# Two hybrid transformer blocks: delta-rule, latent attention, state-space, sliding-window and routed experts

A Trainium2 kernel in Tile, and a series of changes to it. Each change is traced through the code, then its result is given.

The kernel runs two transformer blocks over 256 tokens in phases, each opening its own SBUF pool `ph` and PSUM pool `ps`; most weights come from HBM through `fetch` into tag `raw`, and `parts` splits each into a rounded `whi` and a remainder `wlo`, so that `mm3` forms a product from three matmuls. TensorE writes the PSUM banks of tags `mm`, `sm` and `at`, ScalarE and VectorE evacuate them, and GpSimd takes a few elementwise products. In `block1` the string `PLAN1` gives the code order of the gated-delta groups (`G`), their projections (`P`), the latent (`L`), latent projections (`M`), attention (`A`) and output parts (`oa`, `ob`), spread over three priority streams. Semaphores are placed by Tile; a tile takes a slot of its tag at its first write and gives it back after its last reader, and tiles of one tag are first written in code order.

## The inputs

The reference program's inputs, by name, type and shape:

~~~text
x: float32 [1, 256, 1024]
norm_mix_g: float32 [1, 1024]
w_in: float32 [1, 1024, 6864]
conv_qkv_w: float32 [1, 4, 3072]
gdn_a_log: float32 [1, 8]
gdn_dt_bias: float32 [1, 8]
gdn_norm_g: float32 [1, 128]
mla_q_norm_g: float32 [1, 384]
w_uq: float32 [1, 384, 1536]
mla_kv_norm_g: float32 [1, 256]
w_ukv: float32 [1, 256, 2048]
w_o_gdn: float32 [1, 1024, 1024]
w_o_mla: float32 [1, 1024, 1024]
w_out: float32 [1, 1024, 1024]
norm_ffn_g: float32 [1, 1024]
w_up: float32 [1, 1024, 5632]
conv_ffn_w: float32 [1, 3, 5632]
w_down: float32 [1, 2816, 1024]
norm_final_g: float32 [1024]
positions_2: int32 [1, 256]
norm1_g_2: float32 [1, 1024]
w_in_2: float32 [1, 1024, 8736]
conv_w_2: float32 [1, 4, 3072]
conv_b_2: float32 [1, 3072]
dt_bias_2: float32 [1, 32]
a_log_2: float32 [1, 32]
d_skip_2: float32 [1, 32]
ssd_norm_g_2: float32 [1, 2048]
w_ssd_out_2: float32 [1, 2048, 1024]
q_norm_g_2: float32 [1, 64]
k_norm_g_2: float32 [1, 64]
sinks_2: float32 [1, 16]
w_attn_out_2: float32 [1, 1024, 1024]
w_out_2: float32 [1, 1024, 1024]
norm2_g_2: float32 [1, 1024]
w_router_group_2: float32 [1, 1024, 8]
b_router_group_2: float32 [1, 8]
w_router_expert_2: float32 [1, 8, 1024, 8]
b_router_expert_2: float32 [1, 8, 8]
w_gate_e_2: float32 [1, 64, 1024, 256]
w_up_e_2: float32 [1, 64, 1024, 256]
w_down_e_2: float32 [1, 64, 256, 1024]
~~~

## The kernel

This version passes the check below. Parts that the changes do not touch are left out, as marked.

~~~python
import math
from contextlib import ExitStack, contextmanager
import numpy as np
import concourse.bass as bass
import concourse.tile as tile
from concourse import mybir
from concourse._compat import with_exitstack
F = mybir.dt.float32
R = mybir.dt.float32r
I32 = mybir.dt.int32
AF = mybir.ActivationFunctionType
OP = mybir.AluOpType
AX = mybir.AxisListType
PSUM = bass.MemoryType.PSUM
EPS = 1e-6
BIG = -float(2.0 ** 100)
MAGIC = float(0x5F3759DF)
def _consts():
    p = np.arange(128)
    f32 = np.float32
    parts = {}
    parts["ident"] = np.eye(128, dtype=f32)
# ... lines 23 to 42 left out
    parts["invf"] = np.tile(invf[None, :], (128, 1))
    parts["iota"] = np.tile(np.arange(32, dtype=f32)[None, :], (128, 1))
# ... lines 45 to 47 left out
    parts["iota64"] = np.tile(np.arange(64, dtype=f32)[None, :], (128, 1))
    parts["sel"] = ((p[:, None] % 32 == np.arange(32)[None, :]) & (p[:, None] < 64)).astype(f32)
    parts["desc"] = np.tile((8 - np.arange(8, dtype=f32))[None, :], (128, 1))
    return parts
_C = _consts()
_SETS = {
# ... lines 54 to 57 left out
_CARR = {s: np.ascontiguousarray(np.concatenate([_C[k] for k in ks], axis=1)) for s, ks in _SETS.items()}
PLAN1 = "G0 P1 L0 M0 A0 M1 A1 P2 ob0 G1 M2 A2 ob1 M3 A3 oa0 P3 G2 ob2 gb0 gb1 gb2 gb3 ob3 oa1 G3 cb0 ga0 ga1 ga2 ga3 oa2 oa3"
def pair(t, j):
    return t[:, 2 * j:2 * j + 2, :].rearrange("p a b -> p (a b)")
class Kern:
    def __init__(self, ctx, tc, aps, dbg=None):
        self.ctx, self.tc, self.nc, self.a = ctx, tc, tc.nc, aps
        self.dbg = dbg or {}
        self.flip = 0
    def pools(self):
        tc, e = self.tc, self.ctx.enter_context
        self.cst = e(tc.tile_pool(name="cst", bufs=1))
        self.tp = e(tc.tile_pool(name="tp", bufs=1))
        self.wp = e(tc.tile_pool(name="wp", bufs=1))
    def phase(self, es, name, n512, banks):
        e, tc = es.enter_context, self.tc
        self.ph = e(tc.tile_pool(name=name, bufs=1))
        self.ps = e(tc.tile_pool(name=name + "ps", bufs=1, space=PSUM))
        self.n512, self.banks = n512, banks
    def streams(self, *names):
        at = self.tc.cur_priority
        self.rank = {n: at + 20000 * i for i, n in enumerate(names)}
        self.tc.cur_priority = at + 20000 * len(names)
    @contextmanager
    def on(self, name):
        tc = self.tc
        keep, tc.cur_priority = tc.cur_priority, self.rank[name]
        yield
        self.rank[name], tc.cur_priority = tc.cur_priority, keep
    def T(self, w, name, dt=F):
        if w > 256:
            return self.ph.tile([128, 512], dt, name=name, tag="t512", bufs=self.n512)[:, :w]
        c, b = next((c, b) for c, b in ((32, 26), (128, 5), (256, 4)) if w <= c)
        return self.tp.tile([128, c], dt, name=name, tag=f"t{c}", bufs=b)[:, :w]
    def G(self, tag, bufs, name=None, dt=F):
        return self.ph.tile([128, 512], dt, name=name or tag, tag=tag, bufs=bufs)[:, :]
    def U8(self, name, dt=F):
        return self.tp.tile([128, 8, 256], dt, name=name, tag="u8", bufs=7)
    def bank(self, name="sm"):
        return self.ps.tile([128, 512], F, name=name, tag=name, bufs=self.banks[name])
    def consts(self, key, pool):
        n = _CARR[key].shape[1]
        t = pool.tile([128, n], F, name=key)
        self.nc.sync.dma_start(t, self.a[key])
        at = 0
        for k in _SETS[key]:
            w = _C[k].shape[1]
            self.c[k] = t[:, at:at + w]
            at += w
    def dump(self, key, ap, sl=None):
        if key in self.dbg:
            d = self.dbg[key]
            self.nc.sync.dma_start(d if sl is None else sl(d), ap)
    def rsqrt(self, v, n, name="rs"):
        nc = self.nc
        y, t = self.T(n, name), self.T(n, name + "t")
        nc.vector.tensor_scalar(y.bitcast(I32), v.bitcast(I32), -0.5, MAGIC, op0=OP.mult, op1=OP.add)
        for _ in range(3):
            nc.vector.scalar_tensor_tensor(t, y, -0.5, y, op0=OP.mult, op1=OP.mult)
            nc.vector.tensor_tensor(t, t, v, op=OP.mult)
            nc.vector.scalar_tensor_tensor(y, t, 1.5, y, op0=OP.add, op1=OP.mult)
        return y
    def rstd(self, ssq, n, scale, eps=EPS, name="rs"):
        v = self.T(n, name + "v")
        self.nc.vector.tensor_scalar(v, ssq, scale, eps, op0=OP.mult, op1=OP.add)
        return self.rsqrt(v, n, name)
# ... lines 124 to 139 left out
    NRAW, NHL = 4, 3
    def fetch(self, src, a, b):
        n = a * b
        raw = self.wp.tile([128, 2048], F, name="raw", tag="raw", bufs=self.NRAW)
        raw = raw[:, :n].rearrange("p (a b) -> p a b", a=a)
        self.nc.sync.dma_start(raw, src)
        return raw
    def parts(self, w):
        nc = self.nc
        _, a, b = w.shape
        out = []
        for nm in ("whi", "wlo"):
            t = self.wp.tile([128, 1024], R, name=nm, tag=nm, bufs=self.NHL)
            out.append(t[:, :a * b].rearrange("p (a b) -> p a b", a=a))
        nc.scalar.activation(out[0], w, AF.Copy)
        nc.vector.tensor_tensor(out[1], w, out[0].bitcast(F), op=OP.subtract)
        return out
    def parts4(self, w):
        nc = self.nc
        _, a, b, c = w.shape
        out = []
        for nm in ("whi", "wlo"):
            t = self.wp.tile([128, 1024], R, name=nm, tag=nm, bufs=self.NHL)
            out.append(t[:, :a * b * c].rearrange("p (a b c) -> p a b c", a=a, b=b))
        nc.scalar.activation(out[0], w, AF.Copy)
        nc.vector.tensor_tensor(out[1], w, out[0].bitcast(F), op=OP.subtract)
        return [t.rearrange("p a b c -> p a (b c)") for t in out]
    def split(self, src, hi, lo, scale=None):
        nc = self.nc
        if scale is None:
            nc.scalar.activation(hi, src, AF.Copy)
            nc.vector.tensor_tensor(lo, src, hi.bitcast(F), op=OP.subtract)
        else:
            nc.scalar.activation(hi, src, AF.Copy, scale=scale)
            nc.vector.scalar_tensor_tensor(lo, src, scale, hi.bitcast(F), op0=OP.mult, op1=OP.subtract)
    def mm3(self, out, a, b, first, last):
        mm = self.nc.tensor.matmul
        mm(out, a[0], b[0], start=first, stop=False)
        mm(out, a[0], b[1], start=False, stop=False)
        mm(out, a[1], b[0], start=False, stop=last)
    def feat(self, out, w, x, m=128):
        nk = w[0].shape[1]
        for k in range(nk):
            self.mm3(out, (w[0][:, k, :], w[1][:, k, :]), (x[0][:, k, :], x[1][:, k, :]), k == 0, k == nk - 1)
    def feat2(self, w, x, name="mm"):
        p = self.bank(name)
        for j in range(2):
            self.feat(p[:, j * 256:j * 256 + 256], self.parts(w[:, :, j * 128:j * 128 + 128]), x)
        return p
    def setup(self):
        nc, a = self.nc, self.a
        self.c = {}
        self.consts("consts", self.cst)
        with self.tc.tile_pool(name="c0", bufs=1) as c0:
            self.consts("consts0", c0)
            def rcopy(key):
                t = self.cst.tile([128, self.c[key].shape[1]], R, name=key + "r")
                nc.scalar.activation(t, self.c[key], AF.Copy)
                return t
            self.identr, self.negtr, self.negcr, self.negpr, self.selr = (
                rcopy(k) for k in ("ident", "negt", "negc", "negp", "sel"))
        def rows(name, items):
            t = self.T(128, name)
            at, off = 0, {}
            for key, ap, n in items:
                nc.sync.dma_start(t[at:at + n, :], ap)
                off[key] = at
                at += n
            pt = self.bank()
            nc.tensor.transpose(pt[:, :at], t[:at, :], self.c["ident"][:at, :at])
            o = self.cst.tile([128, 128], F, name=name + "T")
            nc.vector.tensor_copy(o[:, :at], pt[:, :at])
            return {k: o[:, off[k]:off[k] + n] for k, _, n in items}
        r = lambda ap: ap.rearrange("a (n p) -> (a n) p", p=128)
        self.v = {}
        self.v |= rows("va", [("qkvw", a["conv_qkv_w"][0].rearrange("k (n p) -> (k n) p", p=128), 96),
                              ("g1", r(a["norm_mix_g"]), 8), ("gq", r(a["mla_q_norm_g"]), 3),
                              ("gkv", r(a["mla_kv_norm_g"]), 2), ("gdn", r(a["gdn_norm_g"]), 1)])
        fw = a["conv_ffn_w"][0].rearrange("k (n p) -> k n p", p=128)
        self.v |= rows("vb", [("fw0", fw[0], 44), ("fw1", fw[1], 44), ("gf", r(a["norm_ffn_g"]), 8),
                              ("g3", r(a["norm1_g_2"]), 8), ("g4", r(a["norm2_g_2"]), 8)])
        self.v |= rows("vc", [("fw2", fw[2], 44), ("gs", r(a["ssd_norm_g_2"]), 16)])
        self.v |= rows("vd", [("xw", a["conv_w_2"][0].rearrange("k (n p) -> (k n) p", p=128), 96),
                              ("xb", r(a["conv_b_2"]), 24)])
        half = [self.v["qkvw"], self.v["fw0"][:, :22], self.v["fw1"][:, :22], self.v["fw2"][:, :22],
                self.v["xw"], self.v["xb"], self.v["gdn"]]
        for h in half:
            nc.vector.tensor_scalar(h, h, 0.5, None, op0=OP.mult)
        def brow(key, n):
            t = self.cst.tile([128, n], F, name="b_" + key)
            s = a[key]
            nc.sync.dma_start(t, bass.AP(tensor=s.tensor, offset=s.offset, ap=[[0, 128], [1, n]]))
            return t
        self.b = {k: brow(k, n) for k, n in (
            ("gdn_a_log", 8), ("gdn_dt_bias", 8), ("a_log_2", 32), ("dt_bias_2", 32), ("d_skip_2", 32),
            ("sinks_2", 16), ("b_router_group_2", 8), ("b_router_expert_2", 64), ("q_norm_g_2", 64),
            ("k_norm_g_2", 64))}
    def load_x(self):
        x = self.U8("x").rearrange("p (t a) b -> p t (a b)", t=2)
        self.nc.sync.dma_start(x, self.a["x"][0].rearrange("(t p) d -> p t d", p=128))
        return x
    def load_x4(self):
        out = []
        for i in range(4):
            t = self.G("gd", self.NGD, "x4")
            self.nc.sync.dma_start(t, self.a["x"][0][(i // 2) * 128:(i // 2) * 128 + 128, (i % 2) * 512:(i % 2) * 512 + 512])
            out.append(t)
        return out
    def quarters(self, x):
        return x if isinstance(x, list) else [x[:, i // 2, (i % 2) * 512:(i % 2) * 512 + 512] for i in range(4)]
    def row_rstd(self, x, name):
        nc = self.nc
        q4, ssq = self.T(4, name + "q4"), self.T(2, name + "q")
        for i in range(4):
            junk = self.T(512, "junk")
            nc.scalar.activation(junk, self.quarters(x)[i], AF.Square, accum_out=q4[:, i:i + 1])
        nc.vector.tensor_tensor(ssq, q4[:, 0:4:2], q4[:, 1:4:2], op=OP.add)
        return self.rstd(ssq, 2, 1.0 / 1024, name=name)
    def norm_t(self, x, g, name):
        nc = self.nc
        rs = self.row_rstd(x, name)
        hi, lo = self.U8(name + "hi", R), self.U8(name + "lo", R)
        for half in range(2):
            xs = []
            for t in range(2):
                y = self.T(512, name + "x")
                nc.vector.tensor_scalar(y, self.quarters(x)[2 * t + half], rs[:, t:t + 1], None, op0=OP.mult)
                xs.append(y)
            for j in range(2):
                p = self.bank()
# ... lines 270 to 273 left out
                for d in range(2):
                    k = 4 * half + 2 * j + d
                    self.split(p[:, d * 256:d * 256 + 256], hi[:, k, :], lo[:, k, :], scale=g[:, k:k + 1])
        return hi, lo
    def conv2(self, p, out, taps, bias=None):
        nc = self.nc
        for i in range(2):
            o = slice(i * 256, i * 256 + 256)
            if bias is None:
                nc.scalar.activation(out[:, o], p[:, o], AF.Copy, scale=taps[i][0])
            else:
                nc.scalar.activation(out[:, o], p[:, o], AF.Identity, scale=taps[i][0], bias=bias[i])
        for i in range(2):
            for s, w in enumerate(taps[i][1:], 1):
                nc.vector.scalar_tensor_tensor(out[:, i * 256 + s:i * 256 + 256], p[:, i * 256:i * 256 + 256 - s], w,
                                               out[:, i * 256 + s:i * 256 + 256], op0=OP.mult, op1=OP.add)
    def silu_half(self, y, n, out=None):
        nc = self.nc
        t = self.T(n, "th")
        nc.scalar.activation(t, y, AF.Tanh)
        nc.vector.scalar_tensor_tensor(out if out is not None else y, t, 1.0, y, op0=OP.add, op1=OP.mult)
    def gdn_scalars(self, h):
        nc, a = self.nc, self.a
# ... lines 297 to 308 left out
        bt = self.gs.tile([128, 2, 8], F, name="beta")
        nc.scalar.activation(bt, ptv[:, :, 8:16], AF.Tanh, scale=0.5)
        nc.vector.tensor_scalar(bt, bt, 0.5, 0.5, op0=OP.mult, op1=OP.add)
        sp = self.softplus(x.rearrange("p t h -> p (t h)"), 16)
        ea = self.T(8, "ea")
        nc.scalar.activation(ea, self.b["gdn_a_log"], AF.Exp)
        gl = self.gs.tile([128, 2, 8], F, name="glog")
# ... lines 316 to 321 left out
        gc = self.gs.tile([128, 2, 8], F, name="gcum")
        ng = self.gs.tile([128, 2, 8], F, name="ngcum")
        eg = self.gs.tile([128, 2, 8], F, name="eg")
        kd = self.gs.tile([128, 2, 8], F, name="kd")
# ... lines 326 to 330 left out
        nc.scalar.activation(kd, kd, AF.Exp)
        self.gd = dict(beta=bt, glog=gl, ng=ng, eg=eg, kd=kd)
        self.dump("glog", gl)
        self.dump("beta", bt)
    def gdn_proj(self, h, g):
# ... lines 336 to 338 left out
        for i in range(4):
            p = self.feat2(self.fetch(win[:, :, i * 1024 + g * 256:i * 1024 + g * 256 + 256], 8, 256), h)
            y = self.G("pr", 8)
            if i < 3:
# ... lines 343 to 345 left out
                self.silu_half(y, 512)
            else:
                t = self.T(512, "th")
                nc.scalar.activation(t, p, AF.Tanh, scale=0.5)
                nc.vector.scalar_tensor_tensor(y, t, 1.0, p, op0=OP.add, op1=OP.mult)
            out.append(y)
        return out
    def gdn_group(self, g, proj):
        nc, c, mm = self.nc, self.c, self.nc.tensor.matmul
        qT, kT, vT, gate = proj
        U = range(4)
        sl = lambda u: slice(u * 128, u * 128 + 128)
        col = lambda t, u: t[:, u % 2, 2 * g + u // 2:2 * g + u // 2 + 1]
        gd = self.gd
        ident = c["ident"]
        def turned(src):
            p = self.bank()
            for u in U:
                nc.tensor.transpose(p[:, sl(u)], src[:, sl(u)], ident)
            return p
        pq = turned(qT)
        ssq = self.T(8, "ssq")
        u3 = lambda t: t.rearrange("p (u d) -> p u d", u=4)
        def squares(src, out):
            s = self.G("gd", self.NGD, "sq")
            nc.scalar.activation(s, src, AF.Square)
            nc.vector.tensor_reduce(out, u3(s), axis=AX.X, op=OP.add)
        squares(pq, ssq[:, 0:4])
        pk = turned(kT)
        squares(pk, ssq[:, 4:8])
        rs = self.rstd(ssq, 8, 1.0, name="grs")
        bc = self.T(4, "bc")
        gview = lambda t: t[:, :, 2 * g:2 * g + 2].rearrange("p t h -> p h t")
        v4 = lambda t: t.rearrange("p (h t) -> p h t", h=2)
        nc.vector.tensor_tensor(v4(bc), v4(rs[:, 4:8]), gview(gd["beta"]), op=OP.mult)
        fk = self.T(4, "fk")
        nc.vector.tensor_tensor(v4(fk)[:, :, 0:1], v4(rs[:, 4:8])[:, :, 0:1], gview(gd["kd"])[:, :, 0:1], op=OP.mult)
        nc.vector.tensor_tensor(v4(fk)[:, :, 1:2], v4(bc)[:, :, 1:2], gview(gd["eg"])[:, :, 1:2], op=OP.mult)
        kb = self.G("gd", self.NGD, "kb")
        kx = self.G("gd", self.NGD, "kx")
        vb = self.G("gd", self.NGD, "vb")
        bc4 = lambda t: t[:, :, None].to_broadcast([128, 4, 128])
        nc.vector.tensor_tensor(u3(kb), u3(pk), bc4(bc), op=OP.mult)
        nc.vector.tensor_tensor(u3(kx), u3(pk), bc4(fk), op=OP.mult)
        pv = turned(vT)
        for u in U:
            nc.scalar.activation(vb[:, sl(u)], pv[:, sl(u)], AF.Copy, scale=col(gd["beta"], u))
        pkb = turned(kb)
        kbT = self.G("gd", self.NGD, "kbT")
        nc.scalar.activation(kbT, pkb, AF.Copy)
        pd = self.bank()
        for u in U:
            mm(pd[:, sl(u)], col(gd["glog"], u).to_broadcast([128, 128]), c["tri"], start=u == 0, stop=False)
        mm(pd.rearrange("p (u d) -> p u d", u=4), self.identr, self.negtr[:, None, :].to_broadcast([128, 4, 128]),
           start=False, stop=True)
        dT = self.G("gd", self.NGD, "dT")
        for u in U:
            nc.scalar.activation(dT[:, sl(u)], pd[:, sl(u)], AF.Exp, bias=col(gd["ng"], u))
        nc.vector.tensor_tensor(u3(dT), u3(dT), bc4(rs[:, 4:8]), op=OP.mult)
        pkk = self.bank()
        for u in U:
            mm(pkk[:, sl(u)], kT[:, sl(u)], kbT[:, sl(u)], start=True, stop=True)
        lT = self.G("gd", self.NGD, "lT")
        nc.vector.tensor_tensor(lT, pkk, dT, op=OP.mult)
        pkq = self.bank()
        for u in U:
            mm(pkq[:, sl(u)], kT[:, sl(u)], qT[:, sl(u)], start=True, stop=True)
        aT = self.G("gd", self.NGD, "aT")
        nc.vector.tensor_tensor(aT, pkq, dT, op=OP.mult)
        m4 = lambda ap: ap[:, None, :].to_broadcast([128, 4, 128])
        lev = lambda i: m4(c["lev"][:, i * 128:i * 128 + 128])
        xT, x = self.G("gd", self.NGD, "xT"), self.G("gd", self.NGD, "xx")
        nc.vector.tensor_tensor(u3(xT), u3(lT), lev(0), op=OP.mult)
        nc.vector.tensor_tensor(u3(xT), m4(ident), u3(xT), op=OP.subtract)
        px = turned(xT)
        nc.scalar.activation(x, px, AF.Copy)
        for i in range(1, 7):
            mT = self.G("mT", 2)
            nc.gpsimd.tensor_tensor(u3(mT), u3(lT), lev(i), op=OP.mult)
            py = self.bank()
            for u in U:
                mm(py[:, sl(u)], mT[:, sl(u)], x[:, sl(u)], start=True, stop=True)
            y = self.G("gd", self.NGD, "yy")
            nc.scalar.activation(y, py, AF.Copy)
            p1 = self.bank()
            for u in U:
                mm(p1[:, sl(u)], y[:, sl(u)], xT[:, sl(u)], start=True, stop=True)
            if i < 6:
                p2 = self.bank()
                for u in U:
                    mm(p2[:, sl(u)], xT[:, sl(u)], y[:, sl(u)], start=True, stop=True)
                nc.vector.tensor_tensor(x, x, p2, op=OP.subtract)
            nc.vector.tensor_tensor(xT, xT, p1, op=OP.subtract)
        pu = self.bank()
        for u in U:
            mm(pu[:, sl(u)], xT[:, sl(u)], vb[:, sl(u)], start=True, stop=True)
        uu = self.G("gd", self.NGD, "uu")
        nc.scalar.activation(uu, pu, AF.Copy)
        pw = self.bank()
        for hh in range(2):
            u = 2 * hh + 1
            mm(pw[:, hh * 256:hh * 256 + 128], kx[:, sl(u)], xT[:, sl(u)], start=True, stop=True)
            mm(pw[:, hh * 256 + 128:hh * 256 + 256], kx[:, sl(u - 1)], uu[:, sl(u - 1)], start=True, stop=True)
        ws = self.G("gd", self.NGD, "ws")
        nc.scalar.activation(ws, pw, AF.Copy)
        wS = self.bank()
        for hh in range(2):
            w, s = ws[:, hh * 256:hh * 256 + 128], ws[:, hh * 256 + 128:hh * 256 + 256]
            u = 2 * hh + 1
            mm(wS[:, hh * 256:hh * 256 + 128], w, s, start=True, stop=True)
            mm(wS[:, hh * 256 + 128:hh * 256 + 256], qT[:, sl(u)], s, start=True, stop=True)
        wSv = wS.rearrange("p (h b d) -> p h b d", h=2, b=2)
        uv = uu.rearrange("p (h t d) -> p h t d", h=2, t=2)
        nc.vector.tensor_tensor(uv[:, :, 1, :], uv[:, :, 1, :], wSv[:, :, 0, :], op=OP.subtract)
        qs = self.G("gd", self.NGD, "qs")[:, :256]
        for hh in range(2):
            nc.scalar.activation(qs[:, hh * 128:hh * 128 + 128], wSv[:, hh, 1, :], AF.Copy,
                                 scale=col(gd["eg"], 2 * hh + 1))
        po = self.bank()
        for u in U:
            mm(po[:, sl(u)], aT[:, sl(u)], uu[:, sl(u)], start=True, stop=True)
        o = self.G("gd", self.NGD, "oo")
        ov = o.rearrange("p (h t d) -> p h t d", h=2, t=2)
        pov = po.rearrange("p (h t d) -> p h t d", h=2, t=2)
        nc.scalar.activation(ov[:, :, 0, :], pov[:, :, 0, :], AF.Copy)
        nc.vector.tensor_tensor(ov[:, :, 1, :], pov[:, :, 1, :], qs.rearrange("p (h d) -> p h d", h=2), op=OP.add)
        sq = self.T(4, "sq")
        nc.vector.tensor_scalar(sq, rs[:, 0:4], 128.0 ** -0.5, None, op0=OP.mult)
        oq = self.T(4, "oq")
        squares(o, oq)
        for _ in range(2):
            nc.vector.tensor_tensor(oq, oq, sq, op=OP.mult)
        ro = self.rstd(oq, 4, 1.0 / 128, name="ors")
        nc.vector.tensor_tensor(ro, ro, sq, op=OP.mult)
        on = self.G("gd", self.NGD, "on")
        nc.vector.tensor_tensor(u3(on), u3(o), bc4(ro), op=OP.mult)
        pt = turned(on)
        of = self.G("gd", self.NGD, "of")
        nc.vector.scalar_tensor_tensor(of, pt, self.v["gdn"], gate, op0=OP.mult, op1=OP.mult)
        out = [self.ph.tile([128, 512], R, name=n, tag="oa", bufs=2) for n in ("ofhi", "oflo")]
        self.split(of, *out)
        self.dump("o_a", of, lambda d: d[:, g * 512:g * 512 + 512])
        return out
    def attend(self, p, scale, sink=None, bank="sm"):
        nc = self.nc
        nm = self.T(2, "nm")
        nc.vector.tensor_reduce(nm[:, 0:1], p[:, 0:128], axis=AX.X, op=OP.max)
        nc.vector.tensor_reduce(nm[:, 1:2], p[:, 128:384], axis=AX.X, op=OP.max)
        if sink is not None:
            nc.vector.tensor_scalar(nm, nm, scale, sink, op0=OP.mult, op1=OP.max)
            nc.vector.tensor_scalar(nm, nm, -1.0, None, op0=OP.mult)
        else:
            nc.vector.tensor_scalar(nm, nm, -scale, None, op0=OP.mult)
        e = self.ph.tile([128, 384], F, name="pe", tag="pe", bufs=3)
        sm = self.T(2, "sm")
        nc.scalar.activation(e[:, 0:128], p[:, 0:128], AF.Exp, scale=scale, bias=nm[:, 0:1], accum_out=sm[:, 0:1])
        nc.scalar.activation(e[:, 128:384], p[:, 128:384], AF.Exp, scale=scale, bias=nm[:, 1:2],
                             accum_out=sm[:, 1:2])
        if sink is not None:
            es = self.T(2, "es")
            nc.scalar.activation(es, nm, AF.Exp, bias=sink)
            nc.vector.tensor_tensor(sm, sm, es, op=OP.add)
        nc.vector.reciprocal(sm, sm)
        nc.vector.tensor_scalar(e[:, 0:128], e[:, 0:128], sm[:, 0:1], None, op0=OP.mult)
        nc.vector.tensor_scalar(e[:, 128:384], e[:, 128:384], sm[:, 1:2], None, op0=OP.mult)
        pt = self.bank(bank)
        for i in range(3):
            nc.tensor.transpose(pt[:, i * 128:i * 128 + 128], e[:, i * 128:i * 128 + 128], self.c["ident"])
        eT = self.ph.tile([128, 384], F, name="pT", tag="pe", bufs=3)
        nc.scalar.activation(eT, pt[:, :384], AF.Copy)
        return eT
    def mla_latent(self, h):
# ... lines 518 to 520 left out
        for i in range(3):
            cols = 256 if i < 2 else 192
            w = self.fetch(win[:, :, 4112 + i * 256:4112 + i * 256 + cols], 8, cols)
            y = self.T(512, "lat")
            if i < 2:
                nc.scalar.activation(y, self.feat2(w, h), AF.Copy)
            else:
# ... lines 528 to 532 left out
                nc.vector.tensor_copy(kp[0:64, :], p[0:64, 256:512])
                nc.vector.tensor_copy(kp[64:128, :], p[0:64, 256:512])
                self.kpe = self.ml.tile([128, 256], F, name="kpe")
                self.rope1(kp, self.kpe)
            raw.append(y)
        at = lambda i: raw[i // 2][:, (i % 2) * 256:(i % 2) * 256 + 256]
        pn = self.bank()
        for i in range(5):
            sq = self.T(256, "lsq")
            nc.scalar.activation(sq, at(i), AF.Square)
            o = pn[:, 0:256] if i < 3 else pn[:, 256:512]
            nc.tensor.matmul(o, c["ones"], sq, start=i in (0, 3), stop=i in (2, 4))
        rs = []
        for i, n in enumerate((384, 256)):
            v = self.T(256, "lv")
            nc.vector.tensor_scalar(v, pn[:, i * 256:i * 256 + 256], 1.0 / n, EPS, op0=OP.mult, op1=OP.add)
            rs.append(self.rsqrt(v, 256, "lrs"))
        a8 = self.U8("lata", R)
        b2 = self.ml.tile([128, 2, 256], R, name="latb")
        hi = [a8[:, i, :] for i in range(5)]
        lo = [a8[:, 5 + i, :] for i in range(3)] + [b2[:, i, :] for i in range(2)]
        for i in range(5):
            g = self.v["gq"][:, i:i + 1] if i < 3 else self.v["gkv"][:, i - 3:i - 2]
            r = rs[0 if i < 3 else 1]
            nc.vector.scalar_tensor_tensor(at(i), at(i), g, r, op0=OP.mult, op1=OP.mult)
            self.split(at(i), hi[i], lo[i])
        self.latq = a8[:, 0:3, :], a8[:, 5:8, :]
        self.latkv = a8[:, 3:5, :], b2
    def rope1(self, x, out, bank="sm"):
        nc = self.nc
        p = self.bank(bank)
        nc.tensor.matmul(p[:, :256], self.c["perm"], x, start=True, stop=True)
        t = self.T(256, "rp")
        nc.vector.tensor_tensor(t, p[:, :256], self.c["sin"], op=OP.mult)
        nc.vector.tensor_tensor(out, x, self.c["cos"], op=OP.mult)
        nc.vector.tensor_tensor(out, out, t, op=OP.add)
    def mla_proj(self, g):
        nc = self.nc
        xq, xkv = self.latq, self.latkv
        tile = lambda n, w: self.ph.tile([128, 512], F, name=n, tag="aq", bufs=self.NAQ)[:, :w]
# ... lines 573 to 601 left out
    def mla_attn(self, g, qn, qpe, kn, vv):
        nc, mm = self.nc, self.nc.tensor.matmul
        out = [self.ph.tile([128, 512], R, name=n, tag="ob", bufs=2) for n in ("obhi", "oblo")]
        for hh in range(2):
            ps = self.bank("at")
            q0, q1 = slice(hh * 256, hh * 256 + 128), slice(hh * 256 + 128, hh * 256 + 256)
            ka = slice(hh * 256, hh * 256 + 256)
# ... lines 609 to 614 left out
            mm(ps[:, 256:384], self.identr, self.negcr, start=False, stop=True)
            eT = self.attend(ps, 192.0 ** -0.5, bank="at")
            po = self.bank("at")
            mm(po[:, 0:256], vv[:, hh * 128:hh * 128 + 128], eT[:, 0:256], start=True, stop=False)
            mm(po[:, 128:256], vv[:, 256 + hh * 128:256 + hh * 128 + 128], eT[:, 256:384], start=False, stop=True)
# ... lines 620 to 625 left out
    def gate(self, h, wbr, c0, dst, js=range(4)):
        for j in js:
            p = self.feat2(self.fetch(wbr[:, :, c0 + j * 256:c0 + j * 256 + 256], 8, 256), h)
            self.nc.scalar.activation(pair(dst, j), p, AF.Tanh, scale=0.5)
    def out_part(self, w, g, o, acc):
        raw = self.fetch(w[:, 2 * g:2 * g + 2, :], 2, 1024)
# ... lines 632 to 645 left out
    def gated(self, t, y, j, add=None):
        nc = self.nc
        nc.vector.scalar_tensor_tensor(pair(y, j), pair(t, j), 1.0, pair(y, j), op0=OP.add, op1=OP.mult)
        if add is not None:
            nc.vector.tensor_tensor(pair(y, j), pair(y, j), pair(add, j), op=OP.add)
# ... lines 651 to 662 left out
    def branch(self, h, wbr, c0, w, x, nk, j):
        nc = self.nc
        t = self.T(512, "mt")
        nc.scalar.activation(t, self.feat2(self.fetch(wbr[:, :, c0 + j * 256:c0 + j * 256 + 256], 8, 256), h),
                             AF.Tanh, scale=0.5)
        py = self.bank("mm")
        ws = [self.fetch(w[:, k0:k0 + 8, j * 256:j * 256 + 256], 8, 256) for k0 in range(0, nk, 8)]
        for i in range(2):
            for k0 in range(0, nk, 8):
                wt = self.parts(ws[k0 // 8][:, :, i * 128:i * 128 + 128])
                for k in range(8):
                    K = k0 + k
# ... lines 675 to 677 left out
    def merge_first(self, h, wbr, first):
        acc = self.U8("acc")
        for j in range(4):
            t, py = self.branch(h, wbr, *first, j)
            self.nc.vector.scalar_tensor_tensor(acc[:, 2 * j:2 * j + 2, :].rearrange("p a b -> p (a b)"), t, 1.0, py,
                                                op0=OP.add, op1=OP.mult)
        return acc
    def merge(self, x, h, wbr, acc, second, wout):
# ... lines 686 to 688 left out
        for j in range(4):
            if callable(second):
                t = second(j)
            else:
                t, py = self.branch(h, wbr, *second, j)
                nc.vector.scalar_tensor_tensor(t, t, 1.0, py, op0=OP.add, op1=OP.mult)
# ... lines 695 to 703 left out
    def accum(self):
        return [self.bank(n) for n in (("at", "at", "sm", "sm") if "at" in self.banks else ("sm",) * 4)]
    def accum_mm(self, out, m, w, first, last):
        for k in range(2):
            wt = self.parts(w[:, k:k + 1, :])
            for t in range(2):
                s = slice(k * 256 + t * 128, k * 256 + t * 128 + 128)
                for n in range(2):
                    c = slice(n * 512, n * 512 + 512)
                    self.mm3(out[2 * t + n], (m[0][:, s], m[1][:, s]), (wt[0][:, 0, c], wt[1][:, 0, c]),
                             first and k == 0, last and k == 1)
    def accum_add(self, x, out, scale):
        for i in range(4):
            xv = x[:, i // 2, (i % 2) * 512:(i % 2) * 512 + 512]
            self.nc.vector.scalar_tensor_tensor(xv, out[i], scale, xv, op0=OP.mult, op1=OP.add)
    def block1(self):
        tc, a = self.tc, self.a
        wt = lambda n: a[n][0].rearrange("(k p) n -> p k n", p=128)
        with ExitStack() as es:
            e = es.enter_context
            self.phase(es, "ph1", 4, {"mm": 3, "sm": 3, "at": 2})
            self.NGD, self.NAQ = 9, 5
            x = self.load_x4()
            self.setup()
            self.gs = e(tc.tile_pool(name="gs", bufs=1))
            self.ml = e(tc.tile_pool(name="ml", bufs=1))
            self.consts("consts1", self.ml)
            h = self.norm_t(x, self.v["g1"], "n1")
            self.streams("chain", "attn", "fill")
            ya, yb, ta, tb = None, None, None, None
            proj, mla, oa, ob = {}, {}, {}, {}
            win, woa, wob = wt("w_in"), wt("w_o_gdn"), wt("w_o_mla")
            with self.on("chain"):
                self.gdn_scalars(h)
                proj[0] = self.gdn_proj(h, 0)
            for step in PLAN1.split():
                op, g = step[:-1], int(step[-1])
                if op == "G":
                    with self.on("chain"):
                        oa[g] = self.gdn_group(g, proj.pop(g))
                elif op == "A":
                    with self.on("attn"):
                        ob[g] = self.mla_attn(g, *mla.pop(g))
                else:
                    with self.on("fill"):
                        if op == "P":
# ... lines 750 to 752 left out
                        elif op == "M":
                            mla[g] = self.mla_proj(g)
                        elif op == "oa":
                            ya = ya or self.U8("ya")
                            self.out_part(woa, g, oa.pop(g), ya)
                        elif op == "ob":
                            yb = yb or self.U8("yb")
                            self.out_part(wob, g, ob.pop(g), yb)
                        elif op == "ga":
                            ta = ta or self.U8("ta")
# ... lines 763 to 770 left out
            def y(j):
                self.gated(ta, ya, j, yb)
                return pair(ya, j)
# ... lines 774 to 776 left out
    def block1b(self, x):
        with ExitStack() as es:
            self.phase(es, "ph2", 14, {"mm": 3, "sm": 5})
            h = self.norm_t(x, self.v["gf"], "n2")
            self.ffn(x, h)
            self.dump("x2", x)
    def ffn(self, x, h):
# ... lines 784 to 788 left out
        for j in range(11):
            ys = []
            for s in range(2):
# ... lines 792 to 795 left out
                self.conv2(p, y, [[self.v[f"fw{k}"][:, n:n + 1] for k in (2, 1, 0)] for n in (n0, n0 + 1)])
                ys.append(y)
            self.silu_half(ys[0], 512)
            nc.gpsimd.tensor_tensor(ys[0], ys[0], ys[1], op=OP.mult)
# ... lines 800 to 807 left out
    def brow2(self, key):
        s = self.a[key]
        out = []
        for i in range(2):
            g = self.T(512, "gfin")
            self.nc.sync.dma_start(g, bass.AP(tensor=s.tensor, offset=s.offset + i * 512, ap=[[0, 128], [1, 512]]))
            out.append(g)
        return out
    def final_norm(self, x):
        g = self.brow2("norm_final_g")
        rs = self.row_rstd(x, "nf")
        for t in range(2):
            for i in range(2):
                xv = x[:, t, i * 512:i * 512 + 512]
                self.nc.vector.scalar_tensor_tensor(xv, xv, rs[:, t:t + 1], g[i], op0=OP.mult, op1=OP.mult)
    def win2(self):
        return self.a["w_in_2"][0].rearrange("(k p) n -> p k n", p=128)
    def ssd_scalars(self, h):
# ... lines 826 to 839 left out
        dt = self.gs.tile([128, 64], F, name="dt")
# ... lines 841 to 849 left out
        ac = self.gs.tile([128, 64], F, name="ac")
        na = self.gs.tile([128, 64], F, name="na")
        eac = self.gs.tile([128, 32], F, name="eac")
        dte = self.gs.tile([128, 32], F, name="dte")
# ... lines 854 to 861 left out
        acT = self.gs.tile([64, 256], R, name="acT")
# ... lines 863 to 865 left out
    def ssd_group(self, h, g):
# ... lines 867 to 870 left out
        for i in range(3):
# ... lines 872 to 874 left out
            else:
                wt = self.wp.tile([128, 2048], F, name="raw", tag="raw", bufs=self.NRAW)
# ... lines 877 to 889 left out
        def evac(t, p):
            z = self.T(512, "zs")
            nc.scalar.activation(z, p, AF.Tanh, scale=0.5)
            nc.vector.scalar_tensor_tensor(z, z, 1.0, p, op0=OP.add, op1=OP.mult)
            zs.append(z)
# ... lines 895 to 997 left out
    def tokmm(self, x, w, nk, n0, n, kstep, evac):
        banks = [self.bank("mm") for _ in range(2)]
        for k0 in range(0, nk, kstep):
            kk = min(kstep, nk - k0)
            raw = self.fetch(w[:, k0:k0 + kk, n0:n0 + n], kk, n)
            for k1 in range(0, kk, 2):
                wt = self.parts(raw[:, k1:k1 + 2, :])
                for t in range(2):
                    for k in range(2):
                        K = k0 + k1 + k
# ... lines 1008 to 1012 left out
    def rope2(self):
# ... lines 1014 to 1034 left out
        self.sn = self.gs.tile([128, 2, 8], F, name="sn")
        self.cs = self.gs.tile([128, 2, 8], F, name="cs")
# ... lines 1037 to 1062 left out
    def swa_kv(self, h):
        nc = self.nc
        self.vv = self.gs.tile([128, 2, 256], F, name="vv2")
        self.kT = self.gs.tile([128, 4, 256], F, name="kT2")
        kd = []
        def evac(t, p):
            nc.scalar.activation(self.vv[:, t, :], p[:, 256:512], AF.Copy)
            k = self.T(256, "kk")
            self.head_norm(p[:, 0:256], 4, self.b["k_norm_g_2"], k, t)
            d = self.T(512, "kd")
            nc.vector.tensor_copy(d.rearrange("p (h r d) -> p h r d", h=4, r=2),
                                  k.rearrange("p (h d) -> p h d", h=4)[:, :, None, :].to_broadcast([128, 4, 2, 64]))
            kd.append(d)
# ... lines 1076 to 1086 left out
        def evac(t, p):
            q = self.T(512, "qq")
            self.head_norm(p, 8, self.b["q_norm_g_2"], q, t)
            qs.append(q)
# ... lines 1091 to 1127 left out
    def block2(self, x):
        tc, a, nc = self.tc, self.a, self.nc
        wt = lambda n: a[n][0].rearrange("(k p) n -> p k n", p=128)
        with ExitStack() as es:
# ... lines 1132 to 1135 left out
            self.gs = es.enter_context(tc.tile_pool(name="gs2", bufs=1))
# ... lines 1137 to 1154 left out
            def second(j):
                c0 = 6688 + j * 256
                t = self.T(512, "mt")
                nc.scalar.activation(t, self.feat2(self.fetch(self.win2()[:, :, c0:c0 + 256], 8, 256), h),
                                     AF.Tanh, scale=0.5)
                nc.vector.scalar_tensor_tensor(t, t, 1.0, ys[:, 2 * j:2 * j + 2, :].rearrange("p a b -> p (a b)"),
                                               op0=OP.add, op1=OP.mult)
                return t
# ... lines 1163 to 1183 left out
    def router_weights(self):
        nc, a = self.nc, self.a
        w = self.gs.tile([128, 8, 72], F, name="wr")
        nc.sync.dma_start(w[:, :, 0:8], a["w_router_group_2"][0].rearrange("(k p) g -> p k g", p=128))
        we = a["w_router_expert_2"][0].rearrange("g (k p) e -> p k g e", p=128)
        for k in range(8):
            nc.sync.dma_start(w[:, k, 8:72].rearrange("p (g e) -> p g e", g=8), we[:, k])
        self.wr = w
# ... lines 1192 to 1203 left out
    def route(self, hT):
# ... lines 1205 to 1249 left out
        A = self.T(128, "rA")
        self.W = self.gs.tile([128, 2, 64], F, name="rW")
        self.rk = self.gs.tile([128, 2, 64], F, name="rk")
# ... lines 1253 to 1271 left out
        self.rounds = self.gs.tile([1, 1], I32, name="rounds")
        nc.vector.tensor_copy(self.rounds, m1[:1, :])
    def expert_gather(self, h2, b):
        nc, mm = self.nc, self.nc.tensor.matmul
        S = self.T(512, "S", R)
        SW = self.T(512, "SW")
# ... lines 1278 to 1299 left out
        SWT = self.T(512, "SWT")
        nc.vector.tensor_copy(SWT, p)
        return xT, SWT
    def fetch2(self, src, a, b):
        raw = self.ph.tile([128, 2048], F, name="raw2", tag="raw2", bufs=self.NRAW2)
        raw = raw.rearrange("p (a b) -> p a b", a=a)
        self.nc.sync.dma_start(raw, src)
        return raw
    def moe(self, x, h2):
# ... lines 1309 to 1311 left out
        pads = self.ph.tile([128, 2048], R, name="pads")
# ... lines 1313 to 1316 left out
        def up(n):
            zz = self.T(512, "zz")
            for i in range(2):
                e = 2 * n + i
                pz = self.bank("mm")
                for k0 in range(0, 8, 4):
                    if k0 == 0:
                        raw = self.wp.tile([128, 2048], F, name="raw", tag="raw", bufs=self.NRAW)
                    else:
                        raw = self.ph.tile([128, 2048], F, name="raw2", tag="raw2", bufs=self.NRAW2)
# ... lines 1327 to 1330 left out
                    for k1 in range(0, 4, 2):
                        wt = self.parts(rv[:, k1:k1 + 2, :])
                        for k in range(2):
                            K = k0 + k1 + k
# ... lines 1335 to 1371 left out
        def scatter(b):
            SWT = gathered.pop(b)[1]
            for t in range(2):
                for m in range(2):
                    p = self.bank()
                    for q in range(2):
                        mm(p, SWT[:, q * 256 + t * 128:q * 256 + t * 128 + 128], py[2 * b + q][m],
                           start=q == 0, stop=q == 1)
                    xv = x[:, t, m * 512:m * 512 + 512]
                    nc.vector.tensor_tensor(xv, xv, p, op=OP.add)
# ... lines 1382 to 1391 left out
    def overflow(self, x, h2):
# ... lines 1393 to 1398 left out
        base = self.gs.tile([128, 1], F, name="base")
        ecnt = self.gs.tile([128, 1], F, name="ecnt")
        nc.vector.memset(base, 0.0)
        with tc.For_i(0, n) as _:
            nc.vector.tensor_scalar(base, base, 32.0, None, op0=OP.add)
            nc.vector.memset(ecnt, 0.0)
            with tc.For_i(0, 64) as e:
                raw = [self.wp.tile([128, 2048], F, name="raw", tag="raw", bufs=self.NRAW) for _ in range(3)]
# ... lines 1407 to 1422 left out
                S, SW = self.T(64, "xS"), self.T(64, "xSW")
# ... lines 1424 to 1452 left out
                SWT = self.T(256, "xST")
# ... lines 1454 to 1466 left out
    def block3(self, x):
        tc = self.tc
        with ExitStack() as es:
            self.gs = es.enter_context(tc.tile_pool(name="gs3", bufs=1))
            self.phase(es, "ph4", 13, {"mm": 3, "sm": 5})
            self.NRAW2 = 4
            self.router_weights()
            h2, hT = self.h2_parts(x)
            self.route(hT)
            self.moe(x, h2)
            self.overflow(x, h2)
            self.nc.sync.dma_start(self.a["out"][0].rearrange("(t p) d -> p t d", p=128), x)
_NAMES = (
# ... lines 1480 to 1487 left out
def tile_two_blocks(ctx: ExitStack, tc: tile.TileContext, aps):
    k = Kern(ctx, tc, aps)
    k.pools()
    x = k.block1()
    k.block1b(x)
    k.block2(x)
    k.block3(x)
def kernel(**inputs):
# ... lines 1496 to 1499 left out
    for name in _NAMES + tuple(_SETS):
        a = _CARR[name] if name in _SETS else np.ascontiguousarray(inputs[name])
        arrays[f"in_{name}"] = a
        aps[name] = nc.dram_tensor(f"in_{name}", a.shape, mybir.dt.from_np(a.dtype), kind="ExternalInput").ap()
    aps["out"] = nc.dram_tensor("out_0", (1, 256, 1024), F, kind="ExternalOutput").ap()
# ... lines 1505 to 1508 left out
~~~

## The check

Each version is built for the chip and then run in the instruction-level simulator with its race detector on. The run must end, and the outputs must be finite and agree with the reference within bounds. A version can fail by a data race (a PSUM bank conflict among them), a semaphore race, a deadlock, NaN or inf, wrong values, a read of memory that it has not written, or a refusal by the build. The simulator fills memory that was never written with NaN and refuses most reads of bytes that still belong to an earlier tile. Tile gives a tile its slot at its first write; tiles of one tag take their slots in the order in which the code first writes them, while other ready work may be reordered; a deadlock over slots is found when the kernel is built.

## Change 1, to the kernel above

~~~diff
--- before.py
+++ after.py
@@ -482,7 +482,7 @@
         pt = turned(on)
         of = self.G("gd", self.NGD, "of")
         nc.vector.scalar_tensor_tensor(of, pt, self.v["gdn"], gate, op0=OP.mult, op1=OP.mult)
-        out = [self.ph.tile([128, 512], R, name=n, tag="oa", bufs=2) for n in ("ofhi", "oflo")]
+        out = [self.ph.tile([128, 512], R, name=n, tag="ob", bufs=2) for n in ("ofhi", "oflo")]
         self.split(of, *out)
         self.dump("o_a", of, lambda d: d[:, g * 512:g * 512 + 512])
         return out
~~~

The two split outputs of `gdn_group`, `ofhi` and `oflo`, move from tag `oa` to tag `ob`, whose two buffers also serve `obhi` and `oblo` of `mla_attn`. Two things are to be checked: whether the `G0` pair can be released by `oa0` without waiting on a later `ob` tile, and whether `out_part` always reads the pair that its own group wrote.

Tag `ob` has two buffers, and `PLAN1` runs `G0` before `A0`. `ofhi` and `oflo` of `G0` are therefore written first and hold both slots until `oa0` has read them through `self.out_part(woa, g, oa.pop(g), ya)`. `A0` next needs two slots of the same tag for `obhi` and `oblo`, and finds none free.

`oa0` stands behind `ob0` in `PLAN1`. Both are calls of `out_part`, so their matmuls fill banks of the same tags, and a matmul of `oa0` that reads the pair cannot write its bank before `ob0` has written its own. `ob0` multiplies `ob.pop(0)`, which is `obhi` and `oblo` of `A0`. So `obhi` waits for the `G0` pair, the pair for a bank of `oa0`, that bank for one of `ob0`, and that one for `obhi`: two slots held, two tiles waiting.

The pairing of data is right. `oa[g]` and `ob[g]` keep the tile objects, and a slot passes on only after its last reader.

Verdict: it deadlocks.

Result: the version deadlocked.

~~~text
DeadlockException: Deadlock detected!
Tile obhi_1495 (needed by I-1524, InstActivation from kernel.py::170) is waiting for a slot of tag 'ob' of pool 'ph1' (bufs=2); all of that tag's slots are held by ofhi_871, oflo_872.
Tile at_1647 (needed by I-1648, InstMatmult from kernel.py::610) is waiting for a slot of tag 'at' (without tag= or offset=, a tile's tag is its name) of pool 'ph1ps' (bufs=2); all of that tag's slots are held by at_1521, at_1550.
Tile whi_2344 (needed by I-2346, InstActivation from kernel.py::154) is waiting for a slot of tag 'whi' (without tag= or offset=, a tile's tag is its name) of pool 'wp' (bufs=3); all of that tag's slots are held by whi_1984, whi_2016, whi_2331.
[cut]
~~~

## Change 2, to the kernel above

~~~diff
--- before.py
+++ after.py
@@ -241,7 +241,7 @@
     def load_x4(self):
         out = []
         for i in range(4):
-            t = self.G("gd", self.NGD, "x4")
+            t = self.T(512, "x4")
             self.nc.sync.dma_start(t, self.a["x"][0][(i // 2) * 128:(i // 2) * 128 + 128, (i % 2) * 512:(i % 2) * 512 + 512])
             out.append(t)
         return out
@@ -365,14 +365,12 @@
             return p
         pq = turned(qT)
         ssq = self.T(8, "ssq")
-        u3 = lambda t: t.rearrange("p (u d) -> p u d", u=4)
-        def squares(src, out):
-            s = self.G("gd", self.NGD, "sq")
-            nc.scalar.activation(s, src, AF.Square)
-            nc.vector.tensor_reduce(out, u3(s), axis=AX.X, op=OP.add)
-        squares(pq, ssq[:, 0:4])
+        junk = self.T(512, "gj")
+        for u in U:
+            nc.scalar.activation(junk[:, sl(u)], pq[:, sl(u)], AF.Square, accum_out=ssq[:, u:u + 1])
         pk = turned(kT)
-        squares(pk, ssq[:, 4:8])
+        for u in U:
+            nc.scalar.activation(junk[:, sl(u)], pk[:, sl(u)], AF.Square, accum_out=ssq[:, 4 + u:5 + u])
         rs = self.rstd(ssq, 8, 1.0, name="grs")
         bc = self.T(4, "bc")
         gview = lambda t: t[:, :, 2 * g:2 * g + 2].rearrange("p t h -> p h t")
@@ -384,6 +382,7 @@
         kb = self.G("gd", self.NGD, "kb")
         kx = self.G("gd", self.NGD, "kx")
         vb = self.G("gd", self.NGD, "vb")
+        u3 = lambda t: t.rearrange("p (u d) -> p u d", u=4)
         bc4 = lambda t: t[:, :, None].to_broadcast([128, 4, 128])
         nc.vector.tensor_tensor(u3(kb), u3(pk), bc4(bc), op=OP.mult)
         nc.vector.tensor_tensor(u3(kx), u3(pk), bc4(fk), op=OP.mult)
@@ -472,9 +471,9 @@
         sq = self.T(4, "sq")
         nc.vector.tensor_scalar(sq, rs[:, 0:4], 128.0 ** -0.5, None, op0=OP.mult)
         oq = self.T(4, "oq")
-        squares(o, oq)
-        for _ in range(2):
-            nc.vector.tensor_tensor(oq, oq, sq, op=OP.mult)
+        for u in U:
+            nc.scalar.activation(junk[:, sl(u)], o[:, sl(u)], AF.Square, scale=sq[:, u:u + 1],
+                                 accum_out=oq[:, u:u + 1])
         ro = self.rstd(oq, 4, 1.0 / 128, name="ors")
         nc.vector.tensor_tensor(ro, ro, sq, op=OP.mult)
         on = self.G("gd", self.NGD, "on")
@@ -482,7 +481,7 @@
         pt = turned(on)
         of = self.G("gd", self.NGD, "of")
         nc.vector.scalar_tensor_tensor(of, pt, self.v["gdn"], gate, op0=OP.mult, op1=OP.mult)
-        out = [self.ph.tile([128, 512], R, name=n, tag="oa", bufs=2) for n in ("ofhi", "oflo")]
+        out = self.T(512, "ofhi", R), self.T(512, "oflo", R)
         self.split(of, *out)
         self.dump("o_a", of, lambda d: d[:, g * 512:g * 512 + 512])
         return out
@@ -721,7 +720,7 @@
         wt = lambda n: a[n][0].rearrange("(k p) n -> p k n", p=128)
         with ExitStack() as es:
             e = es.enter_context
-            self.phase(es, "ph1", 4, {"mm": 3, "sm": 3, "at": 2})
+            self.phase(es, "ph1", 5, {"mm": 3, "sm": 3, "at": 2})
             self.NGD, self.NAQ = 9, 5
             x = self.load_x4()
             self.setup()
~~~

The `x4`, `ofhi` and `oflo` tiles move to `t512`, which grows to five buffers, and the square sums in `gdn_group` become activations with `accum_out` into a `t512` tile `junk`. Two things are to be checked: whether `norm_t` can finish with four `x4` tiles in `t512`, and whether the `ofhi` and `oflo` that wait for `oa` leave enough slots for `lat`, `th` and `junk`.

Four `x4` tiles take four of the five `t512` slots, and the `junk` tiles of `row_rstd` pass one after another through the fifth, because nothing reads them. The first `y` of `norm_t` takes that slot and is the second and last printed reader of its `x4`, so every `y` hands a slot to the next. `norm_t` finishes.

At `L0` the pair of `G0` and three `lat` make exactly five. `lv`, `lrs` and `lrst` are 256 wide and belong to `t256`, so `L0` ends without a sixth and frees the `lat`. Afterwards two pairs wait together at most, since `oa0` stands before `G2` and `oa1` before `G3`: four slots. The fifth is enough for `th`, read by the next instruction, and for `junk`, whose last square precedes its group's `ofhi` through `ro` and `on`.

The sums agree: by the Trainium skill ("ScalarE: Activation LUTs") the scale acts before the function, so `oq` sums `(sq*o)**2`, which is `sq` twice times the old sum. `u3` is defined before its first use, on `kb`.

Verdict: it passes the check.

Result: the version passed the check.

## Change 3, on top of change 2

~~~diff
--- before.py
+++ after.py
@@ -365,7 +365,7 @@
             return p
         pq = turned(qT)
         ssq = self.T(8, "ssq")
-        junk = self.T(512, "gj")
+        junk = self.G("gd", self.NGD, "gj")
         for u in U:
             nc.scalar.activation(junk[:, sl(u)], pq[:, sl(u)], AF.Square, accum_out=ssq[:, u:u + 1])
         pk = turned(kT)
@@ -471,6 +471,7 @@
         sq = self.T(4, "sq")
         nc.vector.tensor_scalar(sq, rs[:, 0:4], 128.0 ** -0.5, None, op0=OP.mult)
         oq = self.T(4, "oq")
+        junk = self.G("gd", self.NGD, "gj")
         for u in U:
             nc.scalar.activation(junk[:, sl(u)], o[:, sl(u)], AF.Square, scale=sq[:, u:u + 1],
                                  accum_out=oq[:, u:u + 1])
@@ -481,7 +482,7 @@
         pt = turned(on)
         of = self.G("gd", self.NGD, "of")
         nc.vector.scalar_tensor_tensor(of, pt, self.v["gdn"], gate, op0=OP.mult, op1=OP.mult)
-        out = self.T(512, "ofhi", R), self.T(512, "oflo", R)
+        out = [self.ph.tile([128, 512], R, name=n, tag="ob", bufs=2) for n in ("ofhi", "oflo")]
         self.split(of, *out)
         self.dump("o_a", of, lambda d: d[:, g * 512:g * 512 + 512])
         return out
~~~

The scratch tile `junk` of `gdn_group` moves to tag `gd` as two separate tiles, and `ofhi` and `oflo` move from `t512` to the two-buffer tag `ob` that `mla_attn` uses. Two things are to be checked: whether the nine `gd` slots hold each `junk` beside the live tiles, and whether `oa0` can release the `G0` pair without waiting on a later `ob` tile.

The first `junk` of a group is written before the group's `kb`, `kx` and `vb`, so it is the first tile the group takes of tag `gd`, and it ends with the squares of `pk`. The second squares `o`. By then `kx`, `vb` and `xT` have been consumed on the way to `uu` and `ws`; `aT`, `uu`, `ws`, `qs`, `oo` and `junk` are six at most. Nine slots hold them.

`ofhi` and `oflo` of `G0` take both slots of `ob`, because `G0` stands before `A0` in `PLAN1`. They are given back when `oa0` has read them. `A0` needs two slots of `ob` for `obhi` and `oblo`, and waits.

`oa0` and `ob0` are both calls of `out_part`, so their matmuls fill banks of the same tags, and `ob0` stands first in `PLAN1`. A matmul of `oa0` that reads the pair therefore cannot write its bank before `ob0` has written its own, from `ob.pop(0)`, the `obhi` and `oblo` of `A0`. The order asks `obhi` before the banks of `ob0`, those before the banks of `oa0`, and these before the slot of `obhi`.

Verdict: it deadlocks.

Result: the version deadlocked.

~~~text
DeadlockException: Deadlock detected!
Tile obhi_1498 (needed by I-1527, InstActivation from kernel.py::170) is waiting for a slot of tag 'ob' of pool 'ph1' (bufs=2); all of that tag's slots are held by ofhi_874, oflo_875.
Tile at_1650 (needed by I-1651, InstMatmult from kernel.py::610) is waiting for a slot of tag 'at' (without tag= or offset=, a tile's tag is its name) of pool 'ph1ps' (bufs=2); all of that tag's slots are held by at_1524, at_1553.
Tile whi_2350 (needed by I-2352, InstActivation from kernel.py::154) is waiting for a slot of tag 'whi' (without tag= or offset=, a tile's tag is its name) of pool 'wp' (bufs=3); all of that tag's slots are held by whi_1987, whi_2019, whi_2337.
[cut]
~~~
